# A change to a kernel

A Trainium2 kernel in raw Bass. Each change is traced through the code before it is run; then its result is given, and at the end why.

## The inputs

From the reference program:

~~~python
D_MODEL = 1024
BATCH = 1
SEQ = 512
DEPTH = 1
N_HEADS = 16
HEAD_DIM = 64
N_KV = 4
GROUP = N_HEADS // N_KV
ROPE_DIM = HEAD_DIM // 4
ROPE_THETA = 500000.0
CMP_BLOCK = 32
CMP_STRIDE = 16
CMP_HIDDEN = 4 * HEAD_DIM
SEL_BLOCK = 64
SEL_TOPK = 16
WINDOW = 512
Q_BLOCK = 128
CONV_DIM = D_MODEL
CONV_WIDTH = 31
D_FF = ((8 * D_MODEL // 3 + 255) // 256) * 256
EPS = 1e-6
SPLIT_SIZES = [N_HEADS * HEAD_DIM] + [N_KV * HEAD_DIM] * 6 + [3 * N_HEADS, CONV_DIM, CONV_DIM, D_MODEL, D_MODEL]
IN_COLS = sum(SPLIT_SIZES)
_first_inputs = first_inputs
_narrow_inputs = first_inputs
POOL_WINDOWS = (2, 4, 8, 16)
N_POOL_GROUPS = 4
POOL_WIDTH = D_MODEL // 2
POOL_GROUP = POOL_WIDTH // N_POOL_GROUPS
POOL_OUT_GROUP = D_MODEL // N_POOL_GROUPS
DN_HEADS = 8
DN_HEAD_DIM = 128
DN_WIDTH = DN_HEADS * DN_HEAD_DIM
CONV_K = 4
CHUNK = 64
D_FF_2 = 4 * D_MODEL
PLE_DIM = 256
LN_EPS = 1e-5
RMS_EPS = 1e-6
L2_EPS = 1e-6
DEEPNORM_ALPHA = (2.0 * DEPTH) ** 0.25
QKV_WIDTH = 3 * DN_WIDTH
def setup_inputs(seed=0):
    out = dict(first_inputs(seed))
    for name, value in second_inputs(seed + 1).items():
        if name != "x":
            out[name + "_2"] = value
    for name, value in third_inputs(seed + 2).items():
        if name != "x":
            out[name + "_3"] = value
    return out
def setup_inputs(seed=0):
    import zlib
    import numpy as np
    out = dict(_drawn_inputs(seed))
    spreads = {}
    factors = {'g_mix_3': 2.69, 'g_pe_3': 19.821, 'sinks_3': 4.763, 'rel_bias_3': 4.497}
    for name, (base, spread) in spreads.items():
        noise = np.random.default_rng([zlib.crc32(name.encode()), seed]).standard_normal(out[name].shape)
        drawn = base * np.exp(spread * noise) if base else spread * noise
        out[name] = __import__('jax').numpy.asarray(drawn.astype(out[name].dtype))
    for name, factor in factors.items():
        out[name] = (out[name] * factor).astype(out[name].dtype)
    return out
~~~

## The kernel

This version passes the check below. Parts that the changes do not touch are left out, as marked.

~~~python
import math
from contextlib import ExitStack
import numpy as np
import concourse.bass as bass
from concourse import mybir
F32 = mybir.dt.float32
F32R = mybir.dt.float32r
I32 = mybir.dt.int32
ALU = mybir.AluOpType
ACT = mybir.ActivationFunctionType
AX = mybir.AxisListType
P = 128
S = 512
# ... lines 14 to 25 left out
PLANS = {
    1: [("conv_gate", 16), ("qk", 16), ("token_major", 5), ("compress", 4), ("attn_gate", 8), ("conv_merge_gate", 8), ("conv_out", 8),
# ... lines 28 to 35 left out
    first, count, n = {}, {}, 0
# ... lines 37 to 54 left out
CONSTS = {
    1: places(("ident", 128), ("ones", 128), ("swap", 128), ("causal", 128), ("cmp_mask", 4 * NCMP), ("cmp_valid", 4),
# ... lines 57 to 64 left out
def constants():
# ... lines 66 to 75 left out
    put(1, "swap", ((m % DH < 8) & (k == m + 8)) | ((m % DH >= 8) & (m % DH < 16) & (k == m - 8)))
# ... lines 77 to 85 left out
    first = (m % 2 == 1) & (k == m - 1)
# ... lines 87 to 99 left out
def build(nc, t, out, blocks=(1, 2, 3)):
    ctx = ExitStack()
    FIRST, COUNT, LAST, n_units = plan(blocks)
    with ctx:
# ... lines 104 to 121 left out
        big = sb("big", [P, BIG])
# ... lines 123 to 245 left out
        mm_done = sem("mm_done")
        act_read, dve_read = sem("act_read"), sem("dve_read")
# ... lines 248 to 253 left out
        rope_table, swapped, roped = sem("rope_table"), sem("swapped"), sem("roped")
# ... lines 255 to 279 left out
        gate_scaled, proj_done, proj_kept = sem("gate_scaled"), sem("proj_done"), sem("proj_kept")
# ... lines 281 to 304 left out
        def _(sp):
# ... lines 306 to 309 left out
            with sp.Fori(1, n_units // 2) as i:
# ... lines 311 to 315 left out
        def _(pool):
# ... lines 317 to 322 left out
            def low_halves(a, b):
                with pool.Fori(a // 2, b // 2) as i:
# ... lines 325 to 382 left out
        def _(a):
# ... lines 384 to 408 left out
            def rstd(to=1, dst=None):
                a.wait_ge(var_ready, c.add("var"))
                link(a.activation(stat[:, 0], stat[:, 0], ACT.Ln))
                a.activation(stat[:, to] if dst is None else dst, stat[:, 0], ACT.Exp, scale=-0.5).then_inc(rstd_ready, 1)
# ... lines 413 to 419 left out
            def norm_out(gain, bias, dst, extra=None, between=lambda k: None):
                base = c["x_normed"]
                for k in range(KT):
                    a.wait_ge(x_scaled, base + k + 1)
                    if extra is None:
                        a.activation(HI[dst][:, k], X[:, k], ACT.Identity, bias=bias(k), scale=gain(k)).then_inc(hi_made, 1)
                    a.activation(X[:, k], X[:, k], ACT.Identity, bias=bias(k), scale=gain(k)).then_inc(x_normed, 1)
                    if extra is not None:
# ... lines 428 to 444 left out
            def loop(name, epilogue=None, begun=False):
                first, n = FIRST[name], COUNT[name]
                def two(i, begun=False):
                    for u in range(2):
                        s = (first + u) % 2
                        if u or not begun:
                            split_hi(first + 2 * i + u + 1, 1 - s)
                        if epilogue:
                            epilogue(i, u, first + 2 * i + u, s)
                if first == 0 or begun:
                    two(0, begun)
                with a.Fori(1 if first == 0 or begun else 0, n // 2) as i:
                    two(i)
# ... lines 458 to 491 left out
            def token_major(name, n, dst, func=lambda k: ACT.Copy, between=lambda k: None, copied=True, whole=False):
                base = c["tok"]
                for k in range(n + 1):
                    if k < n:
                        U = FIRST[name] + k
                        (pass_hi if whole and k == n - 1 else split_hi)(U + 1, (U + 1) % 2)
                        between(k)
                    if k < n and copied:
                        a.wait_ge(mm_done, U + 1)
                        if k >= 2:
                            a.wait_ge(tok_tr, base + k - 1)
                        a.activation(stat[:, k % 2], bank[U % 2][:], func(k)).then_inc(act_read, 1)
                    if k >= 1:
                        a.wait_ge(tok_tr, base + k)
                        for to, which in dst(k - 1):
                            ins = a.copy(to, bank[6 + (k - 1) % 2].rearrange("p (q n) -> p q n", q=TT)[:, :, which])
                        ins.then_inc(tok_kept, 1)
                c.add("read", n if copied else 0)
                c.add("tok", n)
# ... lines 511 to 518 left out
            def scaled_gate(func):
                base = c["gate_scaled"]
                def epilogue(i, u, U, s):
                    if u == 0:
                        a.wait_ge(gate_scaled, base + i + 1)
                        a.activation(tmp[:, 2], tmp[:, 2], func).then_inc(act_read, 1)
                return epilogue
            def embedding_gates(b):
                base, scaled = c["added"], c["gate_scaled"]
                tables(SIGMOID)
                for n in range(COUNT[f"ple_{b}"]):
# ... lines 530 to 543 left out
                    else:
                        a.wait_ge(gate_scaled, scaled + k + 1)
# ... lines 546 to 560 left out
            def gated(name, func, begun=False, scaled=False):
                tables(SIGMOID if func == ACT.Sigmoid else SILU)
                loop(name, (scaled_gate if scaled else gate)(func), begun)
                c.add("gate_scaled", COUNT[name] // 2 if scaled else 0)
                c.add("read", COUNT[name] // 2)
                c.add("dve_read", COUNT[name] // 2)
            def block_1():
# ... lines 568 to 620 left out
                token_major("token_major", 5, lambda k: [(V_TOK[:, k], slice(0, P))],
# ... lines 622 to 744 left out
            def block_2():
# ... lines 746 to 755 left out
                token_major("beta_a", 1, lambda k: [(BA, slice(0, 16))])
# ... lines 757 to 946 left out
            def block_3():
# ... lines 948 to 979 left out
                token_major("v_3", 5, lambda k: [(VP[:, 2 * k + h, :, halves[h]], halves[h]) for h in range(2)] if k < 4 else
# ... lines 981 to 1058 left out
        def _(v):
# ... lines 1060 to 1152 left out
            def residual_add_shifted(name, factor, between):
                first, used = FIRST[name], c["dve_read"]
                for k in range(KT):
                    if k == 1:
                        v.wait_ge(pivot_made, c.add("pivot"))
# ... lines 1158 to 1169 left out
            def residual_add_final(name):
# ... lines 1171 to 1190 left out
                for k in range(KT):
                    if k == 1:
                        v.wait_ge(pivot_made, c.add("pivot"))
# ... lines 1194 to 1214 left out
            def residual_add(name, factor=None):
                first = FIRST[name]
                with v.Fori(0, COUNT[name] // 2) as i:
                    for u in range(2):
# ... lines 1219 to 1221 left out
                        (v.tensor_tensor(x, x, o, ALU.add) if factor is None else
                         v.scalar_tensor_tensor(x, x, factor, o, ALU.mult, ALU.add)).then_inc(dve_read, 1)
                c.add("dve_read", 8)
            def residual_add_norm(name, factor=None, mean=False, between=lambda k: None):
                first, used = FIRST[name], c["dve_read"]
                for k in range(KT):
                    v.wait_ge(mm_done, first + k + 1)
                    x, o = X[:, k], bank[(first + k) % 2][:]
                    (v.tensor_tensor(x, x, o, ALU.add) if factor is None else
# ... lines 1231 to 1254 left out
            def scaled_operands(name, dst):
                first, n = FIRST[name], COUNT[name] // 2
                reads, used, made = c["act_read"], c["dve_read"], c["made"]
                with v.Fori(0, n) as i:
                    v.wait_ge(mm_done, first + 2 * i + 1)
                    v.tensor_tensor(tmp[:, 2], bank[first % 2][:], stat[:, 1], ALU.mult).then_inc(gate_scaled, 1)
# ... lines 1261 to 1276 left out
            def block_1():
# ... lines 1278 to 1473 left out
                with v.Fori(0, 4) as i:
# ... lines 1475 to 1505 left out
            def squared_relu(name, dst, scaled=False):
# ... lines 1507 to 1509 left out
                with v.Fori(0, 4) as i:
# ... lines 1511 to 1535 left out
            def block_2():
# ... lines 1537 to 1720 left out
                with v.Fori(0, 4) as i:
# ... lines 1722 to 1761 left out
            def embed(b):
# ... lines 1763 to 1765 left out
                for k in range(KT):
                    gate = tmp[:, 2 + k % 2]
                    if b == 3:
                        U = first + 1 + k + k // 5
                        v.wait_ge(mm_done, U + 1)
                        v.tensor_tensor(gate, bank[U % 2][:], stat[:, 0], ALU.mult).then_inc(gate_scaled, 1)
                    if b == 2 and k == 1:
                        v.wait_ge(pivot_made, c.add("pivot"))
# ... lines 1774 to 1907 left out
                    v.tensor_tensor(tmp[:, n % 2], tmp[:, n % 2], tmp[:, 2 + n % 2], ALU.add).then_inc(full_made, 1)
                    v.wait_ge(full_made, full + n + 1)
                    v.tensor_copy(HI[A][:, n], tmp[:, n % 2]).then_inc(hi_made, 1)
                    v.wait_ge(hi_made, made + n + 1)
                    v.tensor_tensor(LO[A][:, n], tmp[:, n % 2], HI[A][:, n].bitcast(F32), ALU.subtract).then_inc(lo_made, 1)
                c.add("made", 8)
                c.add("full", 8)
                c.add("dve_read", 8)
                residual_add_operand("w_o_3", 3, "g_mlp", B)
                variance()
                for q in range(4):
                    squared_relu(f"up_{q}_3", A, True)
                    if q == 0:
                        v.wait_ge(p_in, 32)
                        for k in range(2):
                            to_operand(P3[:, k], E, k)
                    if q < 3:
                        residual_add(f"down_{q}_3")
                residual_add_operand("down_3_3", 3, "g_pe", B)
                variance()
                embed(3)
                variance()
                for k in range(KT):
                    v.scalar_tensor_tensor(X[:, k], X[:, k], col(3, "g_final", k), stat[:, 1], ALU.mult, ALU.mult).then_inc(x_normed, 1)
            for b in blocks:
                {1: block_1, 2: block_2, 3: block_3}[b]()
        @block.tensor
        def _(pe):
            c = Count()
            def three(o, l_hi, l_lo, r_hi, r_lo, start, stop):
                pe.matmul(o, l_hi, r_hi, start=start, stop=False)
                pe.matmul(o, l_hi, r_lo, start=False, stop=False)
                return pe.matmul(o, l_lo, r_hi, start=False, stop=stop)
            def sum_squares():
                pe.wait_ge(sq_added, c.add("sq_added", KT - 1))
                pe.matmul(bank[7][:], ones, stat[:, 1], start=True, stop=True).then_inc(sq_summed, 1)
            def mean():
                pe.wait_ge(x_summed, c.add("x_summed", KT - 1))
                pe.matmul(bank[6][:], ones, stat[:, 0], start=True, stop=True).then_inc(mean_ready, 1)
            def unit(U, s, dst, nk=KT, made=None, before_last=None, to=None):
                pe.wait_ge(w_lo_ready, U + 1)
                for k in range(nk):
                    if before_last and k == nk - 1:
                        before_last()
                    if made is not None:
                        pe.wait_ge(lo_made, made + k + 1)
# ... lines 1954 to 1983 stand in the diff
                    unit(first + 2 * i + 1, (first + 1) % 2, dst)
# ... lines 1985 to 1990 stand in the diff
                    for u, k in ((0, n), (1, n - behind)):
                        s = (first + u) % 2
                        if k == 0:
                            pe.wait_ge(w_lo_ready, first + u + 1)
                        if 0 <= k < KT:
                            if u == 0:
                                pe.wait_ge(lo_made, c["made"] + k + 1)
                            ins = three(bank[s][:], w_hi[:, s, k], w_lo[:, s, k], HI[dst][:, k], LO[dst][:, k], k == 0, k == KT - 1)
                            if k == KT - 1:
                                ins.then_inc(mm_done, 1)
                c.add("made", KT)
            def pivot(ready, value, src):
                def begin():
                    pe.wait_ge(ready, value)
                    pe.matmul(bank[6][:], ones, src, start=True, stop=True).then_inc(pivot_made, 1)
                return begin
# ... lines 2007 to 2028 stand in the diff
                first = FIRST[name]
                abase, dbase = c["act_read"], c["dve_read"]
                banks_free()
                def two(i):
                    pe.wait_ge(act_read, abase + i)
                    unit(first + 2 * i, first % 2, even, made=c["made"] if fresh == even else None)
                    pe.wait_ge(dve_read, dbase + i)
                    unit(first + 2 * i + 1, (first + 1) % 2, odd, made=c["made"] if fresh == odd != even else None)
                if first == 0:
                    pair_fresh(name, even)
                with pe.Fori(1 if first == 0 else 0, COUNT[name] // 2) as i:
                    two(i)
                c.add("act_read", COUNT[name] // 2)
# ... lines 2042 to 2053 stand in the diff
                        pe.wait_ge(reader, c[key] + k)
                        if tok + k > 2:
                            pe.wait_ge(tok_kept, tok + k - 2)
                        for q in range(TT):
                            ins = pe.transpose(bank[6 + (k - 1) % 2][:, q * P:q * P + P], stat[:, (k - 1) % 2, q * P:q * P + P], ident)
# ... lines 2059 to 2064 stand in the diff
                pairs("conv_gate")
                pe.wait_ge(params_in, c.add("params", 16 * 5))
                def swap(k):
                    if k >= 2:
# ... lines 2069 to 2083 stand in the diff
                    ins.then_inc(cmp_sum, 1)
                def one_chunk(m, n, w):
                    if n % 8 == 0:
                        pe.wait_ge(blocks_made, 2 * m + n // 8 + 1)
                    return pe.matmul(bank[6 + m][0:124, 0:256], BLOCKS[:, m, n].rearrange("p g n -> p (g n)"), w,
                                     start=n == 0, stop=n == 15)
                def values_part(k):
                    U = FIRST["compress"] + k
                    pe.wait_ge(w_loaded[U % 2], (U - U % 2) * 8 + 16)
                    for n in range(4):
                        ins = one_chunk(1, 4 * k + n, raw[:, U % 2, 256 * n:256 * n + 256])
                    ins.then_inc(mm_done, 1)
                pe.wait_ge(tok_kept, 5)
                values_part(0)
                values_part(1)
                pe.wait_ge(early_in, 32 + 64)
                for n in range(16):
                    ins = one_chunk(0, n, CW1K[:, n])
                ins.then_inc(cmp_sum, 1)
                values_part(2)
                pe.wait_ge(roped, 14)
                pe.wait_ge(hidden_ready, 1)
                turn_hidden(0)
                values_part(3)
                pe.wait_ge(hidden_ready, 2)
                for mt in range(2):
                    ins = pe.matmul(bank[6][:, 0:124], CW2K[:, mt], HID[:, 0, mt], start=mt == 0, stop=mt == 1)
                ins.then_inc(cmp_sum, 1)
                pe.wait_ge(hidden_ready, 3)
                turn_hidden(1)
                pe.wait_ge(hidden_ready, 4)
                for g in range(NKV):
                    for mt in range(2):
                        ins = pe.matmul(bank[7][0:NCMP, g * DH:(g + 1) * DH], HID[:, 1, mt, g * NCMP:(g + 1) * NCMP], CW2V[:, mt],
                                        start=mt == 0, stop=mt == 1)
                ins.then_inc(cmp_sum, 1)
                FA = FIRST["attn_gate"]
                banks_free()
                for p in range(2):
                    unit(FA + p, (FA + p) % 2, A)
                pe.wait_ge(cmp_ready, 2)
                def scores(n):
                    h, qt = n // 4, n % 4
                    g, q = h // GROUP, QUERIES[:, h, qt * P:qt * P + P]
                    n_cols = 2 * (qt + 1) * P
                    if n % (4 * GROUP) == 0:
# ... lines 2130 to 2180 left out
                    pe.wait_ge(c_kept, h + 1)
                    if n:
                        pe.wait_ge(combined, n)
                    o = bank[7][:, b * 256:b * 256 + 3 * DH].rearrange("p (x d) -> p x d", x=3)
                    for j in range(2):
                        for k in range(qt + 1):
                            pe.matmul(o[:, j], PT[:, b, j, k * P:k * P + P],
                                      V_TOK[:, 2 * j + g // 2, k, (g % 2) * DH:(g % 2) * DH + DH], start=k == 0, stop=k == qt)
                    pe.matmul(o[:, 2], PCT[:, h % 2, qt * P:qt * P + P], VC_T[:, g * DH:(g + 1) * DH],
                              start=True, stop=True).then_inc(pv_done, 1)
                def turn_heads(hp):
                    pe.wait_ge(combined, 8 * hp + 8)
                    for q in range(TT):
                        ins = pe.transpose(bank[3][:, q * P:q * P + P], O_TOK[:, hp % 2, q], ident)
                    ins.then_inc(o_turned, 1)
                pe.wait_ge(act_read, c["act_read"] + 2)
                pe.wait_ge(tok_kept, 5)
                pe.wait_ge(masks_made, 4)
                pe.wait_ge(q_lo_made, 8)
                pe.wait_ge(conv_done, KT * 3 // 4)
                N = NH * TT
                compressed_scores(0)
                scores(0)
                for n in range(N + 2):
                    if n < 6 * KT:
                        gate_filler(n)
                    if 1 <= n <= N:
                        transposes(n - 1)
                    if n + 1 < N:
                        scores(n + 1)
                    if n % 4 == 0 and n // 4 + 1 < NH:
                        compressed_scores(n // 4 + 1)
                    if n >= 2:
                        values(n - 2)
                    if n >= 11 and (n - 11) % 8 == 0 and n < N:
                        turn_heads((n - 11) // 8)
                turn_heads(7)
                c.add("act_read", 8)
                pe.wait_ge(o_read, 8)
                for k in range(KT):
                    U = FIRST["conv_merge_gate"] + k
                    if k:
                        pe.wait_ge(act_read, c["act_read"] + k - 1)
                    unit(U, U % 2, A)
                    if k == 1:
                        mean()
# ... lines 2227 to 2232 stand in the diff
                    scaled_pairs(f"ffn_up_{q}", B, q == 0)
                    single(f"ffn_down_{q}", dve_read, A, COUNT[f"ffn_up_{q}"] // 2, fresh=True,
                           pivot=pivot(pivot_ready, 1, tmp[:, 3]) if q == 2 else None)
            def next_block(b):
                if b == blocks[0]:
                    pe.wait_ge(params_in, 32)
                else:
                    pe.wait_ge(consts_in, 16 * blocks.index(b))
            def made(n):
                pe.wait_ge(lo_made, c.add("made", n))
            def projection(U, s, wait_for, between=lambda j: None):
                for j in range(KT):
                    between(j)
                    if j % 2 == 0:
                        wait_for(j // 2)
                    ins = three(bank[2 + j // 2][:], w_hi[:, s, j], w_lo[:, s, j], HI[E][:, j % 2], LO[E][:, j % 2], j % 2 == 0, j % 2 == 1)
                    if j % 2 and j < KT - 1:
                        ins.then_inc(proj_done, 1)
# ... lines 2251 to 2259 stand in the diff
                c.add("made", KT)
                c.add("act_read", 8)
# ... lines 2262 to 2269 stand in the diff
                        pe.wait_ge(w_lo_ready, U + 1)
                        if n:
                            pe.wait_ge(dve_read, dbase + 4)
                        for j in range(KT):
                            ins = three(bank[2 + j // 2][:], w_hi[:, s, j], w_lo[:, s, j], HI[E][:, j % 2], LO[E][:, j % 2],
                                        j % 2 == 0, j % 2 == 1)
                        ins.then_inc(mm_done, 1)
                        if n == 0:
                            sum_squares()
                        continue
                    pe.wait_ge(gate_scaled, gbase + (k if k == 5 else max(k - 1, 0)))
                    unit(U, s, B, made=c["made"] if k == 0 else None)
                c.add("made", KT)
                c.add("act_read", 8)
                c.add("dve_read", 8)
                c.add("gate_scaled", 8)
            def block_2():
                next_block(2)
                mean()
                sum_squares()
                single("pool_in", act_read, A, paired=True)
                token_major("beta_a", 1)
                def length_squares(k):
                    pe.wait_ge(l2_sq, k + 1)
                    for q in range(TT):
                        at = k // 8 * 32 + q * 8 + k % 8
                        ins = pe.matmul(bank[5][:, at:at + 1], tmp[:, 2 + k % 2, q * P:q * P + P], ones[:, 0:1], start=True, stop=True)
                    ins.then_inc(l2_sum, 1)
                def log_decays():
                    pe.wait_ge(dec_ready, 1)
                    dec = DEC.rearrange("p q h -> p (q h)")
                    pe.matmul(bank[4][:, 0:32], const(2, "sum", 128), dec, start=True, stop=True)
                    pe.matmul(bank[4][:, 32:64], ones, dec, start=True, stop=True)
                    pe.matmul(bank[4][:, 64:96], const(2, "half", 128), dec, start=True, stop=True).then_inc(gc_sum, 1)
                first, base = FIRST["qkv"], c["act_read"]
                banks_free()
                for k in range(24):
                    pe.wait_ge(act_read, base + max(k - 1, 0))
                    unit(first + k, (first + k) % 2, A)
                    if 4 <= k < 20:
                        length_squares(k - 4)
                    if k == 7:
                        log_decays()
                    if k == 21:
                        pe.wait_ge(rows_made, 2)
                        for q in range(TT):
# ... lines 2316 to 2321 left out
                def pool_unit(j):
                    if j == 0:
                        pe.wait_ge(w_lo_ready, U + 1)
                        made(4)
                        banks_free()
# ... lines 2327 to 2405 left out
                        if k == 0:
                            pe.wait_ge(act_read, c["act_read"] + 2 * g + n // KT)
                            pe.wait_ge(w_lo_ready, V + 1)
                        ins = three(bank[1][:], w_hi[:, s, k], w_lo[:, s, k], HI[A][:, k], LO[A][:, k], k == 0, k == KT - 1)
                        if k == KT - 1:
                            ins.then_inc(mm_done, 1)
                for h in range(9):
                    g = h - 1
                    if h < 8:
                        tokens_and_scores(h)
                    if h >= 1:
                        solve(g, 0)
                        pe.wait_ge(pool_scaled, 8)
                        head_gates(g, 0, 2)
                        outputs(g, 0)
                        head_gates(g, 2, 4)
                    else:
                        pool_unit(0)
                        pool_unit(1)
                    for l in range(1, 7):
                        if h < 8:
                            level_x(h, l)
                        if h >= 1:
                            if l in (1, 4):
                                old_state(g, 1 + l // 4)
                            if l in (2, 6):
                                solve(g, 1 + l // 3)
                            if l in (3, 5):
                                outputs(g, 1 + l // 5)
                        if h < 8:
                            level_y(h, l)
                        if h >= 1:
                            if l == 4:
                                solve(g, 2)
                            if l == 5:
                                old_state(g, 3)
                            if l == 6:
                                outputs(g, 3)
                            head_gates(g, 2 + 2 * l, 4 + 2 * l)
                        else:
                            pool_unit(l + 1)
                        if h < 8 and l == 5:
                            level_turn(h)
                    if h >= 1:
                        pe.wait_ge(o_sq, h)
                        pe.wait_ge(s_ready, 3 * g + 3)
# ... lines 2452 to 2457 stand in the diff
                def norm_sums(j):
                    if j == 5:
                        mean()
                        sum_squares()
                for n in range(2):
                    U = FIRST["proj_2"] + n
                    pe.wait_ge(w_lo_ready, U + 1)
                    projection(U, U % 2, lambda j: pe.wait_ge(proj_kept, j + 1) if n else None, (lambda j: None) if n else norm_sums)
                for q in range(4):
                    single(f"up_{q}_2", dve_read, A, paired=q == 0)
                    single(f"down_{q}_2", dve_read, B, fresh=True)
                embed_2()
                mean()
                sum_squares()
            def block_3():
                next_block(3)
                first, base = FIRST["qk_3"], c["dve_read"]
                banks_free()
                pair_fresh("qk_3", A)
                unit(first + 2, first % 2, A, to=2 + first % 2, before_last=sum_squares)
                unit(first + 3, (first + 1) % 2, A, to=2 + (first + 1) % 2)
                pe.wait_ge(bias_in, 32)
                pe.wait_ge(rel_fill, 1)
                pe.matmul(bank[5][0:8, 0:384], REL[0:33], HOT[0:33], start=True, stop=True).then_inc(bias_sum, 1)
                with pe.Fori(2, COUNT["qk_3"] // 2) as i:
                    for u in range(2):
# ... lines 2484 to 2499 stand in the diff
                    h, st = m // 4, 3 - m % 4
                    o = bank[2 + m % 3][:, 0:S - P * st]
                    if m >= 3:
                        pe.wait_ge(a_ready, m - 2)
                    pe.matmul(o, sb_keys(h)[:, st * P:st * P + P], QA[:, h // 2, st * P:],
                              start=True, stop=False, skip_group_check=True)
                    pe.matmul(o[:, 0:P], IDENT_R, CAUSAL_R, start=False, stop=False, skip_group_check=True).then_inc(z_ready, 1)
                def suffix(m):
                    h, st = m // 4, 3 - m % 4
                    o, w = bank[2 + m % 3], S - P * st
                    pe.wait_ge(l_ready, m + 1)
                    ins = pe.matmul(o[:, 0:w], const(3, "minus_sum", 128), LS[:, h % 2, st, 0:w], start=False, stop=st == 3,
                                    skip_group_check=True)
                    if st < 3:
                        if st < 2:
                            pe.wait_ge(later_added, 2 * h + 2 - st)
                        ins = pe.matmul(o[:, P:w], const(3, "minus_ones", 128), LS[:, h % 2, st + 1, 0:w - P],
                                        start=False, stop=True, skip_group_check=True)
                    ins.then_inc(suffixed, 1)
                def values(m):
                    h, st = m // 4, 3 - m % 4
                    if m % 8 == 0 and m:
                        pe.wait_ge(lo_made, c["made"] + m // 4 - 1)
                    pe.wait_ge(a_ready, m + 1)
                    pe.matmul(bank[5][:, st * P:], VP[:, h, st], tmp[:, m % 4, 0:S - P * st], start=m % 8 == 0, stop=m % 8 == 7,
                              skip_group_check=True).then_inc(pv3_done, 1)
                def window_scores(w):
                    h = w // 2
                    pe.wait_ge(sw_kept, w)
                    for j in range(2):
                        n = 2 * (w % 2) + j
                        lo = P if n == 0 else 0
                        ins = pe.matmul(bank[6][:, j * 256 + lo:j * 256 + 256], QB[:, h // 2, n * P:n * P + P],
                                        sw_keys(h // 4, h % 2)[:, (n - 1) * P + lo:(n + 1) * P], start=True, stop=True)
                    ins.then_inc(sw_qk, 1)
                def window_transposes(w):
                    pe.wait_ge(sw_scaled, w + 1)
                    pe.wait_ge(sw_pt, w)
                    for j in range(2):
                        for e in range(1 if w % 2 == j == 0 else 0, 2):
                            ins = pe.transpose(bank[7][:, j * 256 + e * P:j * 256 + e * P + P], SC[:, w % 2, j, e * P:e * P + P], ident)
                    ins.then_inc(sw_tr, 1)
                def window_values(w):
                    h = w // 2
                    pe.wait_ge(sw_pt, w + 1)
                    if w % 4 == 0 and w:
                        pe.wait_ge(lo_made, c["made"] + w // 2)
                    for j in range(2):
                        n = 2 * (w % 2) + j
                        for e in range(1 if n == 0 else 0, 2):
                            ins = pe.matmul(bank[0][:, n * P:n * P + P], VW[:, 2 * (h // 4) + h % 2, n - 1 + e], PTB[:, j, e * P:e * P + P],
                                            start=h % 2 == n == 0, stop=h % 2 == 1 and n == 3 and e == 1, skip_group_check=True)
                    ins.then_inc(sw_pv, 1)
                def gate_filler(i):
                    U = FG + i // 2
                    if i % 2 == 0:
                        pe.wait_ge(w_lo_ready, U + 1)
                        pe.wait_ge(dve_read, c["dve_read"] + i // 2)
                    for k in range(4 * (i % 2), 4 * (i % 2) + 4):
                        ins = three(bank[1], w_hi[:, U % 2, k], w_lo[:, U % 2, k], HI[A][:, k], LO[A][:, k], k == 0, k == KT - 1)
                    if i % 2:
                        ins.then_inc(mm_done, 1)
                banks_free()
                pe.wait_ge(tok_kept, c["tok"])
                pe.wait_ge(bias_placed, 4)
                pe.wait_ge(masks_made, 4 + 2)
                pe.wait_ge(pads_zero, 3 + 8)
                for i in range(34):
                    if i < 32:
                        scores(i)
                        if i % 2 == 0:
                            window_scores(i // 2)
                        gate_filler(i)
                    if 1 <= i <= 32:
                        suffix(i - 1)
                    if i % 2 == 0 and i >= 2:
                        window_transposes(i // 2 - 1)
                    if i >= 2:
                        values(i - 2)
                    if i % 2 and i >= 3:
                        window_values((i - 3) // 2)
                c.add("dve_read", 16)
                made(8)
                first, base = FIRST["up_3"], c["dve_read"]
                banks_free()
                with pe.Fori(0, 4) as i:
                    for u in range(2):
                        U, s = first + 2 * i + u, (first + u) % 2
                        pe.wait_ge(dve_read, base + 2 * i + (u - 1 if base + u else 0))
                        pe.wait_ge(w_lo_ready, U + 1)
                        for k in range(KT):
                            ins = three(bank[s if k < 4 else 2 + s][:], w_hi[:, s, k], w_lo[:, s, k], HI[B][:, k], LO[B][:, k],
# ... lines 2592 to 2597 stand in the diff
                        single_after_norm("up_0_3", B)
                    else:
                        single(f"up_{q}_3", dve_read, B)
                    single(f"down_{q}_3", dve_read, A, fresh=True)
                    if q == 0:
                        made(2)
                embed_3()
                sum_squares()
            for b in blocks:
                {1: block_1, 2: block_2, 3: block_3}[b]()
def units(w):
    K, N = w.shape
    n = -(-N // P)
    u = np.zeros((n, P, KT, P), np.float32)
    w = np.pad(w, ((0, 0), (0, n * P - N)))
    u[:, :, 0:K // P] = w.reshape(K // P, P, n, P).transpose(2, 1, 0, 3)
    return u.reshape(n, P, KT * P)
def interleave(*parts):
    return np.stack(parts, 1).reshape(-1, P, KT * P)
def embedding_units(gate, proj):
    four = proj.reshape(2, P, 2, 4, P).transpose(2, 1, 3, 0, 4).reshape(2, 1, P, KT * P)
    g = units(gate)
    return four[0], four[1], g
def vec(v):
    return np.asarray(v).reshape(-1, P).T
def stream_1(z):
    w = z["w_in"]
    edges = np.cumsum([0] + [NH * DH] + [NKV * DH] * 6 + [3 * NH] + [D] * 4)
    q, kc, vc, ks, vs, kw, vw, ng, ua, ub, ga, gc = [units(w[:, a:b]) for a, b in zip(edges[:-1], edges[1:])]
    parts = [interleave(ub, ua), kc, vc, ks, kw, q, vs, vw, ng]
    parts.append(np.asarray(z["cmp_v_w1"]).reshape(4, 4, P, 256).transpose(0, 2, 1, 3).reshape(4, P, KT * P))
    parts += [ga, gc, units(z["w_conv_out"]), units(z["w_out"])]
    for a, b in ((0, D), (D, 2 * D), (2 * D, DFF1)):
        parts.append(interleave(units(z["w_ffn_gate"][:, a:b]), units(z["w_ffn_up"][:, a:b])))
        parts.append(units(z["w_ffn_down"][a:b]))
    return parts
def stream_2(z):
    w = z["w_in_2"][0]
    edges = np.cumsum([0, D // 2, 3 * D, D, 16, D, D])
    pool, qkv, gz, ba, ga, gb = [units(w[:, a:b]) for a, b in zip(edges[:-1], edges[1:])]
    pw = z["pool_w_2"][0].reshape(4, P, 2, P).transpose(1, 0, 2, 3).reshape(1, P, KT * P)
    first, second, gates = embedding_units(z["ple_gate_w_2"][0], z["ple_proj_w_2"][0])
    parts = [pool, ba, qkv, pw, interleave(gz, gb), ga, units(z["w_out_2"][0]), first, second]
    for q in range(4):
        parts += [units(z["w_up_2"][0][:, q * D:(q + 1) * D]), units(z["w_down_2"][0][q * D:(q + 1) * D])]
    return parts + [gates]
# ... lines 2644 to 2651 left out
    first, second, gates = embedding_units(z["w_pg_3"][0], z["w_pe_3"][0])
    return parts + [first, gates[0:5], second, gates[5:8]]
def columns(z):
# ... lines 2655 to 2658 left out
    for name, key in (("g_mix", "norm_mix_g"), ("conv_b", "conv_b"), ("conv_ng", "conv_norm_g"), ("conv_nb", "conv_norm_b"),
                      ("b_conv_out", "b_conv_out"), ("g_ffn", "norm_ffn_g"), ("g_final", "norm_final_g")):
        put(1, name, vec(z[key]))
# ... lines 2662 to 2712 left out
~~~

## The check

Each version is built for the chip and then run in the instruction-level simulator with its race detector on. The run must end, and the outputs must be finite and agree with the reference within bounds. A version can fail by a data race, a semaphore race, a deadlock, NaN or inf, wrong values, a read of memory that it has not written, or a refusal by the build. The simulator fills memory that was never written with NaN and refuses most reads of bytes that still belong to an earlier tile.

## Change 1, to the kernel above

~~~diff
--- before.py
+++ after.py
@@ -1954,30 +1954,43 @@
                     ins = three(bank[s if to is None else to][:], w_hi[:, s, k], w_lo[:, s, k], HI[dst][:, k], LO[dst][:, k],
                                 k == 0, k == nk - 1)
                 ins.then_inc(mm_done, 1)
-            def banks_free():
-                pe.wait_ge(act_read, c["act_read"])
-                pe.wait_ge(dve_read, c["dve_read"])
-                if c["gate_scaled"]:
-                    pe.wait_ge(gate_scaled, c["gate_scaled"])
+            last = {"reader": None}
+            def banks_free(first=False):
+                for key, reader in (("act_read", act_read), ("dve_read", dve_read), ("gate_scaled", gate_scaled)):
+                    n = c[key] - (first and last["reader"] == key)
+                    if n > 0:
+                        pe.wait_ge(reader, n)
+            def other_bank_free():
+                if last["reader"] == "act_read":
+                    pe.wait_ge(act_read, c["act_read"])
+                if last["reader"] == "dve_read":
+                    pe.wait_ge(dve_read, c["dve_read"])
             def single_after_norm(name, dst):
                 first, base = FIRST[name], c["dve_read"]
-                banks_free()
+                banks_free(True)
                 unit(first, first % 2, dst, made=c["made"], before_last=sum_squares)
                 c.add("made", KT)
+                other_bank_free()
                 unit(first + 1, (first + 1) % 2, dst)
                 with pe.Fori(1, COUNT[name] // 2) as i:
                     for u in range(2):
                         pe.wait_ge(dve_read, base + 2 * i + u - 1)
                         unit(first + 2 * i + u, (first + u) % 2, dst)
                 c.add("dve_read", COUNT[name])
+                last["reader"] = "dve_read"
             def scaled_pairs(name, dst, fresh=False):
                 first, gbase, dbase = FIRST[name], c["gate_scaled"], c["dve_read"]
-                banks_free()
+                banks_free(True)
                 if fresh:
                     unit(first, first % 2, dst, made=c["made"], before_last=sum_squares)
                     c.add("made", KT)
+                    other_bank_free()
                     unit(first + 1, (first + 1) % 2, dst)
-                with pe.Fori(1 if fresh else 0, COUNT[name] // 2) as i:
+                else:
+                    unit(first, first % 2, dst)
+                    other_bank_free()
+                    unit(first + 1, (first + 1) % 2, dst)
+                with pe.Fori(1, COUNT[name] // 2) as i:
                     pe.wait_ge(gate_scaled, gbase + i)
                     unit(first + 2 * i, first % 2, dst)
                     pe.wait_ge(dve_read, dbase + i)
@@ -1985,6 +1998,7 @@
                 c.add("gate_scaled", COUNT[name] // 2)
                 c.add("act_read", COUNT[name] // 2)
                 c.add("dve_read", COUNT[name] // 2)
+                last["reader"] = "dve_read"
             def pair_fresh(name, dst, behind=4):
                 first = FIRST[name]
                 for n in range(KT + behind):
@@ -2007,22 +2021,23 @@
             def single(name, reader, dst, nk=KT, fresh=False, pivot=None, paired=False):
                 first, key = FIRST[name], "act_read" if reader is act_read else "dve_read"
                 base = c[key]
-                banks_free()
-                def two(i, before_last=None):
+                banks_free(not paired)
+                def two(i, before_last=None, begin=False):
                     for u in range(2):
-                        pe.wait_ge(reader, base + 2 * i + (u - 1 if base + u else 0))
+                        if begin and u:
+                            other_bank_free()
+                        if not begin:
+                            pe.wait_ge(reader, base + 2 * i + u - 1)
                         unit(first + 2 * i + u, (first + u) % 2, dst, nk, c["made"] if fresh and u == 0 else None,
                              before_last if u else None)
-                begin = 0
-                if pivot is not None:
-                    two(0, pivot)
-                    begin = 1
                 if paired:
                     pair_fresh(name, dst)
-                    begin = 1
-                with pe.Fori(begin, COUNT[name] // 2) as i:
+                else:
+                    two(0, pivot, True)
+                with pe.Fori(1, COUNT[name] // 2) as i:
                     two(i)
                 c.add(key, COUNT[name])
+                last["reader"] = key
                 if fresh:
                     c.add("made", nk)
             def pairs(name, even=0, odd=0, fresh=None):
@@ -2042,12 +2057,17 @@
                 c.add("dve_read", COUNT[name] // 2)
                 if fresh is not None:
                     c.add("made", KT)
+                last["reader"] = "dve_read"
             def token_major(name, n, between=lambda k: None, reader=act_read):
                 tok, key = c["tok"], "act_read" if reader is act_read else "dve_read"
+                banks_free(True)
                 for k in range(n + 1):
                     if k < n:
                         U = FIRST[name] + k
-                        pe.wait_ge(reader, c[key] + max(k - 1, 0))
+                        if k == 1:
+                            other_bank_free()
+                        if k:
+                            pe.wait_ge(reader, c[key] + k - 1)
                         unit(U, U % 2, A)
                         between(k)
                     if k >= 1:
@@ -2059,6 +2079,7 @@
                         ins.then_inc(tok_tr, 1)
                 c.add(key, n)
                 c.add("tok", n)
+                last["reader"] = None
             def block_1():
                 pe.wait_ge(early_in, 32)
                 sum_squares()
@@ -2069,15 +2090,21 @@
                         pe.wait_ge(roped, k - 1)
                     pe.matmul(bank[2 + k % 2][:], const(1, "swap", 128), QK[:, ROPED[k]], start=True, stop=True).then_inc(swapped, 1)
                 first, base = FIRST["qk"], c["act_read"]
-                banks_free()
+                banks_free(True)
                 for j in range(16):
+                    if j == 1:
+                        other_bank_free()
                     pe.wait_ge(act_read, base + max(j - 1, 0))
                     unit(first + j, (first + j) % 2, A)
                     if j and QK_ORDER[j - 1] < 14:
                         pe.wait_ge(act_read, base + j)
                         swap(ROPED.index(QK_ORDER[j - 1]))
                 c.add("act_read", 16)
-                token_major("token_major", 5, lambda k: swap(13) if k == 0 else None)
+                last["reader"] = "act_read"
+                def last_swap():
+                    pe.wait_ge(act_read, c["act_read"])
+                    swap(13)
+                token_major("token_major", 5, lambda k: last_swap() if k == 0 else None)
                 def turn_hidden(m):
                     for mt in range(2):
                         ins = pe.transpose(bank[2 + m][:, mt * 124:(mt + 1) * 124], HID_T[:, m, mt * P:mt * P + P], ident[0:124, 0:124])
@@ -2227,6 +2254,7 @@
                     if k == 4:
                         sum_squares()
                 c.add("act_read", KT)
+                last["reader"] = "act_read"
                 single("conv_out", dve_read, B, fresh=True)
                 single("attn_out", dve_read, A, fresh=True)
                 for q in range(3):
@@ -2251,9 +2279,11 @@
                 ins.then_inc(mm_done, 1)
             def embed_2():
                 abase = c["act_read"]
-                banks_free()
+                banks_free(True)
                 for n in range(KT):
                     U = FIRST["ple_2"] + n
+                    if n == 1:
+                        other_bank_free()
                     pe.wait_ge(act_read, abase + max(n - 1, 0))
                     unit(U, U % 2, A, made=c["made"] if n == 0 else None,
                          before_last=pivot(x_added, 1, X[:, 0]) if n == 1 else None)
@@ -2262,8 +2292,10 @@
                 c.add("dve_read", 8)
             def embed_3():
                 dbase, gbase = c["dve_read"], c["gate_scaled"]
-                banks_free()
+                banks_free(True)
                 for n in range(COUNT["ple_3"]):
+                    if n == 1:
+                        other_bank_free()
                     U = FIRST["ple_3"] + n
                     s, k = U % 2, n - 1 - n // 6
                     if n in (0, 6):
@@ -2452,6 +2484,7 @@
                         pe.matmul(bank[7][:], ones, tmp[:, 0], start=True, stop=True).then_inc(o_sum, 1)
                 c.add("act_read", 16)
                 pe.wait_ge(o_kept, 8)
+                last["reader"] = None
                 single("gate_a_2", act_read, A)
                 single("w_out_2", dve_read, B, fresh=True, pivot=pivot(dve_read, c["dve_read"] + 1, X[:, 0]))
                 made(2)
@@ -2484,16 +2517,16 @@
                         pe.wait_ge(dve_read, base + 2 * i + u - 1)
                         unit(first + 2 * i + u, (first + u) % 2, A)
                 c.add("dve_read", COUNT["qk_3"])
+                last["reader"] = "dve_read"
                 pe.wait_ge(bias_in, 32 + 16)
                 pe.wait_ge(bias_kept, 1)
                 for k in range(4):
                     pe.matmul(bank[2 + k][:], const(3, "turn", 128), BIAS_T[:, 2 * k:2 * k + 2], start=True, stop=True)\
                       .then_inc(bias_turned, 1)
-                banks_free()
+                banks_free(True)
                 U = FIRST["kb_3"]
                 unit(U, U % 2, A)
                 c.add("dve_read", 1)
-                banks_free()
                 token_major("v_3", 5, reader=dve_read)
                 FG = FIRST["gate_a_3"]
                 def scores(m):
@@ -2592,6 +2625,7 @@
                                         k % 4 == 0, k % 4 == 3)
                         ins.then_inc(mm_done, 1)
                 c.add("dve_read", 8)
+                last["reader"] = "dve_read"
                 single("w_o_3", dve_read, A, fresh=True)
                 for q in range(4):
                     if q == 0:
~~~

### Trace

1. Hunks in order.
   - `banks_free(first)` lowers one wait by one, on the semaphore named in `last["reader"]`; `other_bank_free` makes up the difference.
   - `single_after_norm`, `scaled_pairs` and `single`: the first unit starts early and the second calls `other_bank_free()`. In `scaled_pairs` and `single` the Fori now always starts at 1.
   - `pairs` only sets `last`.
   - `token_major` gains `banks_free(True)`, an extra call at k == 1, and no reader wait at k == 0.
   - Block 1 qk: the same split at j == 1, and `last_swap` gains an `act_read` wait.
   - After conv_merge_gate, `last` becomes act_read.
   - `embed_2` and `embed_3`: split at n == 1.
   - After the head loop of block 2, `last` becomes None.
   - Block 3: `last` is set after qk_3, kb_3 uses `banks_free(True)`, one full `banks_free()` before v_3 is removed, and `last` is set after up_3.
   - The first units of the split phases write bank 0 or 1, except in `embed_3`, where n=0 writes banks 2 to 5. The semaphores are act_read, dve_read and gate_scaled.

2. Legality of the new names. `last` is a dict defined before every user in the same engine function. `banks_free` shadows `first` with a boolean only inside itself. With counts of 0, `n > 0` skips the wait, where the old code waited for 0 on act_read and dve_read. No operand changes.

3. The invariant: the last unit of a phase lies in bank (F-1)%2 and the new first unit in F%2, so a count of c-1 must cover everything but that last read. For `single`, the loop waits `base + 2 * i + u - 1` before unit 2i+u, so one increment belongs to one unit. With 8 units and base b, the last bank is released by b+8 and the other by b+7. The new phase waits b+7, which is exactly the old steady-state condition. That holds if F follows on directly.

4. `pairs`, then block 1 qk. Even units are released by act_read (abase+i), odd ones by dve_read (dbase+i). After 8 pairs, `last` is dve_read. qk unit j=0 uses the even bank: act_read is waited in full (8) and dve_read to 7. At j=1, `other_bank_free` waits dve_read 8 before the odd bank is written. At j=2 act_read base+1 is the old wait; j=15 waits base+14. No write reaches a bank under read.

5. `token_major` in block 1. `last` is act_read, set after the 16 units. k=0 waits act_read c-1, so qk unit 14 is read and its bank is free. k=1 waits c in full twice. Does `swap(13)` lose its input? It read a QK tile whose ACT copy used to be covered by the k=0 wait. `last_swap` now has `pe.wait_ge(act_read, c["act_read"])` with c not yet raised by 5, so the tile is complete. The `roped` wait remains. The k-1 transposes wait `c[key] + k` as before.

6. Beta_a, n=1. `pool_in` was paired, so it had a full wait and then set act_read. beta_a waits c-1, and its bank is that of pool_in unit 2. k==1 is never inside `k < n`, so `other_bank_free` is never called. Is pool_in's last bank written unprotected? The next writer is qkv behind `banks_free()` without an argument, which waits act_read in full, beta_a included. Closed.

7. Attention of block 1. `token_major` left None, and the compress units write banks 6 and 7. attn_gate has a full `banks_free()`. conv_merge_gate runs on `c["act_read"] + k - 1`; then c rises by KT and `last` is act_read. conv_out unit 0 waits c-1. Unit 1 waits c through `other_bank_free`, since conv_out sets `last` to dve_read only later. attn_out follows with dve_read c-1, then c.

8. `scaled_pairs`. Fresh q=0: act_read and gate_scaled in full, dve_read c-1; unit 0 with `sum_squares` on bank 7, guarded by its own `sq_added`; then dve_read c. For q=1,2 the units of the old trip 0 are written out. The old waits there were gbase+0 and dbase+0, both covered: gate_scaled by the full wait, dve_read by `other_bank_free`. Trip 1 waits gbase+1 and dbase+1, and the last of 12 units (i=5) waits dbase+5. The following ffn_down sees gate_scaled in full and dve_read c-1, which covers odd unit 9; unit 11 is covered before its own bank returns.

9. Pivot in `single`. `two(0, pivot, True)` passes `before_last` only for u=1, as before. For w_out_2 the pivot waits dve_read c+1, raised after unit 0's mm_done; that precedes unit 1 on PE, so no cycle forms. `other_bank_free` there waits the last act_read of gate_a_2, which needs no later mm_done. Bank 6 is still written behind its own wait.

10. Block 2 end. proj_2 writes banks 2 to 5; up_0_2 is paired and gets the full wait. embed_2: n=0 in the bank of down_3_2's unit 6, with dve_read c-1; n=1 waits c. It leaves `last` as dve_read although it adds to both counts. Would a stale value hurt? Block 3 opens with plain `banks_free()`. Closed.

11. kb_3 and v_3. qk_3 runs in pairs, so kb_3 lies in the bank opposite its last unit and waits dve_read c-1. Then c rises by 1. v_3 k=0 goes to the bank of qk_3's last unit; the wait is the new c minus 1, which is exactly that read. k=1 returns to kb_3's bank and waits c. The last of five, k=4, waits c+3. The removed full wait is thus made up. The bias matmuls on banks 2 to 5 precede it and keep their own waits.

12. up_3 to w_o_3. Each up_3 unit uses bank s and 2+s; w_o_3 touches only 0 and 1. dve_read c-1 releases bank first%2, c the other. Which of the two reads carries the increment is left out, but the same semaphore already guarded both banks inside the loop at one unit's distance.

13. embed_3. n=0 writes banks 2 to 5, not bank F%2. n=1 writes the bank of down_3_3's last unit, so the full wait is needed exactly there, and `if n == 1: other_bank_free()` stands before it. n=2 uses the bank of down_3_3's unit 6, already covered. n=6 and n=7 keep dbase+4 and gbase+5.

14. Transitive order. Did ACT or DVE rely on mm_done of a new first unit implying that the last read was complete? Operand rewrites of A or B are against PE reads, and the matmuls complete in program order, so mm_done still covers them. `tmp` and `stat` uses across ACT and DVE at the phase edges (conv_gate to qk above all) lie partly in lines left out. Where the printed code shows them, they have their own waits, such as `gate_scaled` and `tok_tr`. No fault is shown there.

15. Weighing. Banks, counts and cycles all close. The riskiest new access is v_3's first unit after kb_3, closed by `n = c[key] - (first and last["reader"] == key)` with c already raised by 1. What is left is a hidden scratch buffer that leaned on the old full wait, which would be a data race. The forecast is that the version passes.

Verdict before the run: it passes the check (chance of passing: 86 in 100).

### Result

The version passed the check. It also gave the right result on a Trainium2 chip.

## Why change 1 passed

A near version failed with a data race:

~~~text
RaceCondition: Single-core race (core 0)
READ(big) without proper synchronization with prior op WRITE(big) which is Activation instruction #108, but this READ is only synchronized with Activation instructions through #107.
Prior Instruction I-551 : ACT Activation wait:S[mm_done]>=32 out=[dt.float32@big_set+8688:[[21592, 128], [1, 512]]] in=[dt.float32@bank_set+512:[[4096, 128], [1, 512]], 0, 0.125, 0] func=ActivationFunctionType.Copy  update:S[act_read]++1
[cut]
~~~

From that version to this one:

~~~diff
--- before.py
+++ after.py
@@ -2102,5 +2102,8 @@
                 c.add("act_read", 16)
                 last["reader"] = "act_read"
-                token_major("token_major", 5, lambda k: swap(13) if k == 0 else None)
+                def last_swap():
+                    pe.wait_ge(act_read, c["act_read"])
+                    swap(13)
+                token_major("token_major", 5, lambda k: last_swap() if k == 0 else None)
                 def turn_hidden(m):
                     for mt in range(2):
~~~

Most printed phase edges guard only PSUM banks 0 and 1, but in block 1 the old full wait also protected an SBUF read. The qk loop swaps `QK_ORDER[j - 1]`, so the tile of the sixteenth unit is left for `swap(13)` inside `token_major` at k = 0. Formerly `pe.wait_ge(reader, c[key] + max(k - 1, 0))` waited there for all 16 qk reads.

Now `banks_free(True)` with `last["reader"] = "act_read"` waits one less. That suffices for the bank, but not for the tile. `other_bank_free()` restores the count only at k == 1, after the swap. The line that keeps it right is `pe.wait_ge(act_read, c["act_read"])` in `last_swap`, before c rises by 5.

The near version lacked it. Its message names the write as `wait:S[mm_done]>=32`, the 32nd unit, 16 conv_gate plus 16 qk. Its `update:S[act_read]++1` marks instruction #108, while the read was ordered only through #107: one increment short. The reader is likely `swap(13)`, since the message names only its buffer, `big`.

The rule comes from the code and the message: where a count is lowered for a bank, every other buffer that the old wait covered must still be covered by some wait before it is used. The chip run of this version gave the right result; the near version on a chip is not run.

The trace in hindsight. Step 5 decided it: it asked whether `swap(13)` lost its cover and closed it with the `last_swap` wait.

False in step 7: "the compress units write banks 6 and 7". They call `one_chunk(1, ...)`, so bank 7 only; bank 6 takes the CW1K products.

False in step 8: "the last of 12 units (i=5)", said for q=1,2. With D_FF 2816, only q=2 has 12 units. q=1 has 16, last i=7, waiting dbase+7; the argument still holds.

Step 15 called v_3's first unit the riskiest; the near run shows the swap as a proven danger.

Steps 12 and 14 rested partly on left-out DVE and ACT lines. The pass shows no race there in the simulator, and the chip result was right.

To carry over. When a full semaphore wait is lowered by one because only a PSUM bank needs it, list every other access placed after it that relied on the full count, such as a deferred swap of the last tile, and give each that no other wait covers a wait for the full count before it.
